# A change to a kernel

A Trainium2 kernel in raw Bass. Each change is traced through the code before it is run; then its result is given, and at the end why.

## The inputs

From the reference program:

~~~python
D_MODEL = 1024
BATCH = 1
SEQ = 256
DEPTH = 2
GRID_W = 64
MEM_LEN = 256
HEAD_DIM = 64
DA_HEADS = 4
DA_VDIM = 2 * HEAD_DIM
DA_QK = DA_HEADS * 2 * HEAD_DIM
DA_V = DA_HEADS * DA_VDIM
Q_BLOCK = 128
NA_HEADS = 8
NA_W = NA_HEADS * HEAD_DIM
NA_WIN_ROWS = 8
NA_WIN_COLS = 16
NA_QCOLS = 16
NA_KCOLS = 32
SC_W = 512
SC_K = 3
N_BRANCH = 3
BRANCH_W = 512
IN_SPLITS = (DA_QK, DA_QK, DA_V, NA_W, NA_W, NA_W, SC_W, SC_W, SC_W, N_BRANCH * D_MODEL)
IN_COLS = 7680
XA_HEADS = 4
XA_DIM = D_MODEL // XA_HEADS
D_FF = 2816
FFN_K = 3
ROPE_THETA = 10000.0
LN_EPS = 1e-5
D_MIX = D_MODEL
GLA_HEADS = 4
GLA_DK = 64
GLA_DV = 128
GLA_QK = GLA_HEADS * GLA_DK
GLA_WIDTH = GLA_HEADS * GLA_DV
GLA_LOWRANK = 16
GLA_TAU = 16.0
GLA_CHUNK = 64
SSD_HEADS = 8
SSD_HEADDIM = 64
SSD_WIDTH = SSD_HEADS * SSD_HEADDIM
SSD_GROUPS = 2
SSD_STATE = 64
SSD_BC = SSD_GROUPS * SSD_STATE
SSD_CONV = 4
SSD_CONV_DIM = SSD_WIDTH + 2 * SSD_BC
SSD_CHUNK = 128
D_FF_2 = 3584
N_EXPERTS = 8
TOP_K = 2
EPS = 1e-6
def setup_inputs(seed=0):
    out = dict(first_inputs(seed))
    for name, value in second_inputs(seed + 1).items():
        if name != "x":
            out[name + "_2"] = value
    return out
def setup_inputs(seed=0):
    import zlib
    import numpy as np
    out = dict(_drawn_inputs(seed))
    spreads = {}
    factors = {'lam_q1': 3.766,
     'lam_q2': 4.191,
     'lam_k2': 5.825,
     'subln_g': 8.0,
     'rpb': 8.0,
     'ffn_conv_b': 7.385,
     'norm1_w_2': 3.745,
     'gla_a_b_2': 5.076,
     'gla_norm_w_2': 8.0,
     'conv_b_2': 6.269,
     'ssd_norm_w_2': 26.762,
     'norm2_w_2': 3.473,
     'final_norm_w_2': 23.072,
     'd_skip_2': 30.057}
    for name, (base, spread) in spreads.items():
        noise = np.random.default_rng([zlib.crc32(name.encode()), seed]).standard_normal(out[name].shape)
        drawn = base * np.exp(spread * noise) if base else spread * noise
        out[name] = __import__('jax').numpy.asarray(drawn.astype(out[name].dtype))
    for name, factor in factors.items():
        out[name] = (out[name] * factor).astype(out[name].dtype)
    return out
~~~

## The kernel

This version passes the check below. Parts that the changes do not touch are left out, as marked.

~~~python
import math
from contextlib import ExitStack, contextmanager
import numpy as np
import concourse.bass as bass
from concourse import mybir
F32 = mybir.dt.float32
F32R = mybir.dt.float32r
ALU = mybir.AluOpType
ACT = mybir.ActivationFunctionType
AX = mybir.AxisListType
P = 128
TOK = 256
D = 1024
KD = D // P
DEPTH = 2
ALPHA = (2.0 * DEPTH) ** 0.25
SLOTS = 9
CH = 2048
# ... lines 19 to 33 left out
SLOT_OF = (4, 3, 1, 0)
# ... lines 35 to 38 left out
    def __init__(self, eng, own, given=()):
        self.eng, self.own, self.last = eng, own, own
        self.here, self.followed = {s.name: 1 for s in given}, set()
    def now(self, sem):
        return self.here.get(sem.name, 0)
    def bump(self, sem, by=1):
        self.followed.add(sem.name)
        self.here[sem.name] = self.here.get(sem.name, 0) + by
    def next(self, sem, by=1):
        self.bump(sem, by)
        return self.now(sem)
    def count(self, sem):
        self.last = sem if sem is not None else self.own
        self.bump(self.last)
        return self.last
# ... lines 54 to 63 left out
C_ID, C_ROT, C_COS, C_SIN, C_TRI, C_BAN, C_DIAG, C_WIN, C_HALF, C_EPS1, C_EPS2, C_ONE, C_IOTA = (
    0, 128, 256, 512, 768, 896, 1024, 1152, 1216, 1218, 1219, 1220, 1221)
C_LIVE = C_IOTA + P
C_ALL = C_LIVE + 1
# ... lines 68 to 105 left out
def program(nc, io):
    w_in, w_branch, w_mix, xa_q, xa_kv, xa_o, ffn_in, ffn_out = (
        io[n] for n in ("w_in", "w_branch", "w_mix_out", "xa_q", "xa_kv", "xa_o", "ffn_w_in", "ffn_w_out"))
    with ExitStack() as ctx:
# ... lines 110 to 113 left out
        def sem(name):
            return ctx.enter_context(nc.semaphore(name))
        def tiles(ap, k):
            return ap.rearrange("p (k t) -> p k t", k=k)
        def spread(ap, k):
            return ap.rearrange("p (o t) -> p o t", o=1).broadcast_to([P, k, ap.shape[1]])
# ... lines 120 to 122 left out
        xT = sb("xT", KD, TOK)
        work = sb("work", 2 * CH)
        yT = tiles(work[:, 0:CH], KD)
        merged = tiles(work[:, CH:2 * CH], KD)
        bias = work[:, 0:3072].rearrange("p (h j c) -> p h j c", h=8, j=6)
# ... lines 128 to 139 left out
        const = sb("const", C_ALL)
        ones = sb("ones", P)
# ... lines 142 to 144 left out
        std = sb("std", TOK)
# ... lines 146 to 149 left out
        eln = sb("eln", 24)
# ... lines 151 to 164 left out
        with ExitStack() as loads:
            with ExitStack() as twin:
                xs = [in_scope(twin, n, KD, TOK, dt=F32R) for n in ("xs_hi", "xs_lo")]
# ... lines 168 to 189 left out
        highs = [chunk_high[:, :], ring_low[:, 5, :], ring_low[:, 2, :]]
# ... lines 191 to 195 left out
        def ring(s):
            return ring_head[:, s, :] if s < 6 else ring_tail[:, s - 6, :]
# ... lines 198 to 201 left out
        eps1, eps2, one = (const[:, c:c + 1] for c in (C_EPS1, C_EPS2, C_ONE))
        banks = ctx.enter_context(nc.psum_tensor("bank", [P, 8, 512], F32))
        bank = [banks[:, b, :] for b in range(8)]
# ... lines 205 to 221 left out
        stats = std[:, 0:48].rearrange("p (j q s) -> p j q s", j=2, q=4)
        moments = std[:, 48:52].rearrange("p (j c) -> p j c", j=2)
        dev, rinv, shift = (std[:, c:c + 2] for c in (52, 54, 56))
        xn = tiles(flat[:, 0:CH], 2)
        xn_pieces = flat[:, 0:CH].rearrange("p (j a h c) -> p j a h c", j=2, a=2, h=2)
        mix_banks, xa_banks, ffn_banks = (((4, 5), (6, 7)), (4, 6, 5, 7)), (((4, 5), (6, 7)), (2, 3, 4, 5)), (((0, 1), (3, 4)), (5, 6, 7, 4))
        def feature(k, out_of):
            return bank[out_of[k // 2]][:, (k % 2) * TOK:(k % 2 + 1) * TOK]
        htok = work[:, CH:2 * CH].rearrange("p (t d) -> p t d", t=2)
# ... lines 231 to 234 left out
        slots = const[:, C_IOTA:C_IOTA + P]
        w_loaded = [sem(f"w_loaded{s}") for s in range(6)]
        w_used = [sem(f"w_used{s}") for s in range(6)]
        bank_full = [sem(f"bank_full{b}") for b in range(8)]
        bank_free = [sem(f"bank_free{b}") for b in range(8)]
# ... lines 240 to 246 stand in the diff
        y_turned, x_turned, xn_first, xn_second, x_half = (sem(n) for n in ("y_turned", "x_turned", "xn_first", "xn_second", "x_half"))
        answer_ready = sem("answer_ready")
        mixer_in, peak_ready, exp_ready, probs_ready = (
            sem("mixer_in"), sem("peak_ready"), sem("exp_ready"), sem("probs_ready"))
# ... lines 251 to 260 left out
        down_done, x_hi_ready, x_lo_ready = sem("down_done"), sem("x_hi_ready"), sem("x_lo_ready")
        product_ready, act_hi_ready = ([sem(f"{n}{i}") for i in range(2)] for n in ("product_ready", "act_hi_ready"))
        part_hi, part_done, gate_silu, turn_ready, turned, eact_hi_ready, eact_ready = (sem(n) for n in (
            "part_hi", "part_done", "gate_silu", "turn_ready", "turned", "eact_hi_ready", "eact_ready"))
# ... lines 265 to 277 left out
        chunk_hi, chunk_lo, chunk_done, src_ready, src_hi, src_lo = (
            sem(n) for n in ("chunk_hi", "chunk_lo", "chunk_done", "src_ready", "src_hi", "src_lo"))
# ... lines 280 to 291 left out
        def kpn(w):
            return w.rearrange("(k p) n -> p k n", p=P)
# ... lines 294 to 323 left out
                    split()
                split()
        @block.sync
# ... lines 327 to 333 stand in the diff
                sp.wait_ge(w_used[s], f.now(w_used[s]))
                f.bump(w_used[s])
                if s in held:
                    sp.wait_ge(chunk_done, held.pop(s))
                pieces = pieces if isinstance(pieces, list) else [pieces]
                k, n = pieces[0].shape[1], sum(piece.shape[2] for piece in pieces) if apart is None else NARROW
                dst = tiles(ring(s)[:, 0:k * n], k)
                at = 0
                for piece in pieces:
                    sp.dma_start(dst[:, :, at:at + piece.shape[2]], piece).then_inc(loaded[s], 16)
# ... lines 344 to 351 left out
            for l in range(DEPTH):
                with f.trip(LAYERS[l]):
# ... lines 354 to 360 left out
                    for i, (w, c) in enumerate(parts):
                        load(kpn(w)[:, :, c * CW:(c + 1) * CW], SLOT_OF[i % 4])
                        if (l, i) == (0, 1):
                            sp.dma_start(const[:, C_ROT:C_HALF], io["const"][:, C_ROT:C_HALF]).then_inc(const_in, 16)
# ... lines 365 to 400 left out
        def _(pool):
# ... lines 402 to 408 left out
            for l in range(DEPTH):
                src = io["rpb"][l].rearrange("h j i -> (h j i)")
# ... lines 411 to 418 left out
            for l in range(DEPTH):
                with f.trip(LAYERS[l]):
                    pool.wait_ge(x_ready, f.now(x_ready) + 1)
                    f.bump(x_ready, 3)
                    pool.wait_ge(x_lo_ready, 4 + 12 * l)
                    pool.dma_start(par[:, :], io["par1"][l]).then_inc(par_in, 16)
                    for side in range(2):
                        for h in range(8):
                            at = io["windows"][l, :, h, 1 - side:7 - side, 63:127]
                            src = bass.AP(at.tensor, at.offset, [[8 * 7 * 127 - 1, 64], [127, 6], [1, 64]])
                            pool.wait_ge(chunk_done, CHUNKS * l + 3 + (8 * side + h) * 10 // 16)
                            pool.dma_start(bias[64 * side:64 * side + 64, h], src).then_inc(bias_in, 16)
# ... lines 431 to 434 left out
            pool.wait_ge(x_ready, f.now(x_ready) + 1)
            f.bump(x_ready)
            for l in range(DEPTH):
                pool.dma_start(par2[l], io["par2"][l]).then_inc(par2_in, 16)
                pool.dma_start(kb[0:16, 2 + l, :], io["gla_a_w_2"][l]).then_inc(par2_in, 16)
                pool.dma_start(kb[16:17, 2 + l, :], io["gla_a_b_2"][l]).then_inc(par2_in, 16)
            pool.dma_start(eln[:, 0:8], io["fin"]).then_inc(par2_in, 16)
# ... lines 442 to 445 left out
        def _(pe):
            f = Follow(pe, tensor_step, free)
            spent = []
            def mm(out, lhsT, rhs, start, stop, done=None, **kw):
                ins = nc.tensor.matmul(out, lhsT, rhs, start=start, stop=stop, **kw)
                if done is not None:
                    ins.then_inc(f.count(done), 1)
                elif spent:
                    ins.then_inc(f.count(w_used[spent.pop()]), 1)
            def open_bank(b):
                pe.wait_ge(bank_free[b], f.now(bank_free[b]))
                f.bump(bank_free[b])
# ... lines 458 to 460 left out
                elif t % 2 == 0:
                    pe.wait_ge(pieces, f.next(pieces))
            pieces_in = {x_hi_ready.name: 0, x_lo_ready.name: 0}
# ... lines 464 to 472 stand in the diff
                released = max(n for n, (p, t, j) in enumerate(order) if p < 2)
                for n, (p, t, j) in enumerate(order):
                    if before is not None:
                        before(p, t, j)
                    w, y, cols, out = wl if p == 2 else wh, x[p == 1], slice(j * P, (j + 1) * P), bank[b][:, j * TOK:(j + 1) * TOK]
                    lhsT, rhs = (y[:, t, cols], w[:, t, :]) if turned else (w[:, t, cols], y[:, t, :])
                    if n == released:
                        nc.tensor.matmul(out, lhsT, rhs, start=False, stop=False, skip_group_check=True).then_inc(chunk_done, 1)
                    else:
                        end = n == len(order) - 1
                        mm(out, lhsT, rhs, n == 0, end, bank_full[b] if end else None, skip_group_check=True)
# ... lines 484 to 496 stand in the diff
                open_bank(b)
                wh, wl = tiles(high[:, 0:n], KD), tiles(ring_low[:, at, 0:n], KD)
                for t in range(KD):
                    for p in range(3):
                        lhsT, rhs = (wh, wh, wl)[p][:, t, :], xs[p == 1][:, t, :]
# ... lines 502 to 507 left out
            def modulation(at, folds, first, full=False):
                for n in folds:
                    for j in range(2):
                        ins = nc.tensor.matmul(bank[at][:, 2 * (n - first) + j:2 * (n - first) + j + 1], fold(n)[:, j * P:(j + 1) * P], one,
                                               start=True, stop=True)
                if full:
# ... lines 514 to 523 stand in the diff
                    mm(bank[at][:, 0:TOK], ones[:, :], squares[:, t, :], t == 0, t == KD - 1, var_ready if t == KD - 1 else None)
            def flipped(out, src, done=None):
                ins = nc.tensor.transpose(out, src, ident)
                if done is not None:
                    ins.then_inc(f.count(done), 1)
                elif spent:
                    ins.then_inc(f.count(w_used[spent.pop()]), 1)
            def piece_turned(q, into):
                for j in range(2):
# ... lines 533 to 541 stand in the diff
                        for j in range(2):
                            flipped(feature(k, out_of)[:, j * P:(j + 1) * P], xn[:, j, k * P:(k + 1) * P], x_turned if k % 2 and j else None)
            def idle_products(n, b=7):
                for _ in range(n):
                    nc.tensor.matmul(bank[b][:, :], zeros[:, 0:P], zeros[:, :], start=True, stop=True)
            def norm_var(at=4, idle=(5, 8), rest=None, b=7):
                idle_products(idle[0], b)
                for q in range(4):
                    var_piece(q, at)
                if rest is not None:
                    rest()
                idle_products(idle[1], b)
            def turn_probs(u, n):
# ... lines 555 to 557 left out
                for i in range(n):
                    ins = nc.tensor.transpose(bank[b][:, i * P:(i + 1) * P], probs[:, u % 2, i * P:(i + 1) * P], ident)
                ins.then_inc(f.count(bank_full[b]), 1)
            def probs_turned(u):
                pe.wait_ge(bank_free[4 + u % 2], f.now(bank_free[4 + u % 2]))
            def ffn(which, n, cover=None, summed_pair=None):
# ... lines 564 to 571 left out
                def first():
# ... lines 573 to 601 left out
                def down(p, step):
# ... lines 603 to 607 left out
                    for t, m in [(t, m) for m in range(KD) for t in range(2)] if final else [(t, m) for t in range(2) for m in range(KD)]:
# ... lines 609 to 617 left out
                               ffn_summed if (t, m % 2) == (1, 1) else None, skip_group_check=True)
                            if (t, m % 2) == (1, 1) and m > 1 and summed_pair is not None:
                                summed_pair(m // 2 - 1)
                        else:
# ... lines 622 to 639 stand in the diff
                            pe.wait_ge(const_in, 16)
                            for j in (0, 2, 1, 3):
                                open_bank(j)
                                mm(bank[j][:, :], rot, (qa, ka)[j // 2][:, 2 * (j % 2):2 * (j % 2) + 2, :], True, True, bank_full[j])
                    def fill(u):
                        for k in fills(u):
                            three(6 + k % 2, 6 + k, xs, turned=k in (4, 5))
# ... lines 647 to 691 left out
                    def late(sem, value, t0):
                        def before(p, t, j):
# ... lines 694 to 698 left out
                    def piece_within(n, into):
                        def before(p, t, j):
# ... lines 701 to 788 left out
            for l in range(DEPTH):
# ... lines 790 to 955 left out
                else:
# ... lines 957 to 964 left out
                    for q in range(4):
                        open_bank(4 + q)
                        for i in range(4):
                            ins = nc.tensor.transpose(bank[4 + q][:, i * P:(i + 1) * P],
# ... lines 969 to 1003 left out
                    def turn():
                        pe.wait_ge(turn_ready, f.next(turn_ready))
                        for j in range(ETILES):
                            ins = nc.tensor.transpose(both[:, j, :], eact[:, j * P:(j + 1) * P], ident)
# ... lines 1008 to 1031 left out
                    def experts():
# ... lines 1033 to 1037 left out
                        for e in range(EXPERTS):
# ... lines 1039 to 1060 left out
                            for t in range(2):
                                ins = nc.tensor.transpose(bank[0][:, t * P:(t + 1) * P], weigh[:, t, :], ident)
                            ins.then_inc(f.count(back_full), 1)
# ... lines 1064 to 1069 left out
                    def last_norm():
                        for q in (2, 3, 0, 1):
                            pe.wait_ge(squares_ready, f.next(squares_ready))
                            for t in (2 * q, 2 * q + 1):
                                mm(bank[0][:, 0:TOK], ones[:, :], squares[:, t, :], t == 4, t == 3, var_ready if t == 3 else None)
# ... lines 1075 to 1083 left out
        def _(dve):
            f = Follow(dve, vector_step, free)
            v = nc.vector
            cos2, sin2 = (spread(const[:, c:c + TOK], 2) for c in (C_COS, C_SIN))
            def pairs(b):
                return tiles(bank[b][:, :], 2)
# ... lines 1090 to 1100 stand in the diff
                v.tensor_tensor(ring_low[:, at, 0:n], ring(at)[:, 0:n], highs[i % 3][:, 0:n].bitcast(F32), ALU.subtract).then_inc(chunk_lo, 1)
            def mixer_low(l, i):
                count, at, high, n = mixer_place(l, i)
                dve.wait_ge(chunk_hi, count + 1)
                dve.wait_ge(chunk_lo, count)
                v.tensor_tensor(ring_low[:, at, 0:n], ring(at)[:, 0:n], high[:, 0:n].bitcast(F32), ALU.subtract).then_inc(chunk_lo, 1)
            def normed(src, gains, biases=None, halves=(x_hi, x_lo), covered=None):
                hi, lo = halves
                dve.wait_ge(std_ready, f.next(std_ready))
                v.reciprocal(std[:, :], std[:, :]).then_inc(f.count(inv_ready), 1)
                if covered is not None:
                    covered()
                dve.wait_ge(inv_ready, f.now(inv_ready))
                for k in range(KD):
                    v.scalar_tensor_tensor(yT[:, k, :], src[:, k, :], gains[:, k:k + 1], std[:, :],
                                           ALU.mult, ALU.mult).then_inc(f.count(scaled if k % 2 else vector_step), 1)
                for q in range(4 if biases is not None else 0):
                    dve.wait_ge(x_hi_ready, f.next(x_hi_ready))
                    for k in (2 * q, 2 * q + 1):
                        v.scalar_tensor_tensor(lo[:, k, :], yT[:, k, :], biases[:, k:k + 1], hi[:, k, :].bitcast(F32),
                                               ALU.add, ALU.subtract).then_inc(f.count(x_lo_ready if k % 2 else vector_step), 1)
            def piece_moments(q, into):
                dve.wait_ge(y_turned, f.next(y_turned))
# ... lines 1124 to 1133 stand in the diff
                v.scalar_tensor_tensor(shift, moments[:, :, 0], -1.0, rinv, ALU.mult, ALU.mult).then_inc(f.count(inv_ready), 1)
            def first_normalised(into):
                dve.wait_ge(inv_ready, f.now(inv_ready))
                for h in range(2):
                    v.tensor_scalar(xn_pieces[:, 0, :, h, :], pairs(into[0][h]), rinv[:, 0:1], shift[:, 0:1],
                                    ALU.mult, ALU.add).then_inc(f.count(xn_first), 1)
            def lows(gains, biases, out_of, halves):
                hi, lo = halves
                for q in range(4):
                    dve.wait_ge(x_hi_ready, f.next(x_hi_ready))
                    if q < 2:
                        for k in (2 * q, 2 * q + 1):
                            v.tensor_scalar(xT[:, k, :], feature(k, out_of), gains[:, k:k + 1], biases[:, k:k + 1],
                                            ALU.mult, ALU.add).then_inc(f.count(vector_step), 1)
                        dve.wait_ge(f.last, f.now(f.last))
                    else:
                        kept_in = (x_half, x_ready)[q - 2]
                        dve.wait_ge(kept_in, f.next(kept_in))
                    part = slice(2 * q, 2 * q + 2)
                    v.tensor_tensor(lo[:, part, :], xT[:, part, :], hi[:, part, :].bitcast(F32), ALU.subtract).then_inc(f.count(x_lo_ready), 1)
            def mods_take(n, l, at, width, b):
                column = at if l else 0
                dve.wait_ge(mods_full, n)
                v.tensor_copy(mods[:, l, at:at + width], bank[b][:, column:column + width]).then_inc(mods_taken, 1)
            def fold_down(n):
                w = tiles(ring_tail[:, n % 3, :], KD)
                dve.wait_ge(mod_scaled, n + 1)
                v.tensor_tensor(w[:, 0:4, :], w[:, 0:4, :], w[:, 4:8, :], ALU.add).then_inc(fold_step, 1)
                dve.wait_ge(fold_step, 2 * n + 1)
                v.tensor_tensor(w[:, 0:2, :], w[:, 0:2, :], w[:, 2:4, :], ALU.add).then_inc(fold_step, 1)
                dve.wait_ge(fold_step, 2 * n + 2)
                v.tensor_tensor(fold(n), w[:, 0, :], w[:, 1, :], ALU.add).then_inc(folded, 1)
            def residual(n, b, done):
                v.scalar_tensor_tensor(yT[:, 2 * n:2 * n + 2, :], xT[:, 2 * n:2 * n + 2, :], ALPHA, pairs(b),
                                       ALU.mult, ALU.add).then_inc(f.count(done), 1)
            def peaks(u, scale, add=None):
# ... lines 1170 to 1172 left out
                if add is None:
                    v.tensor_scalar(s, pairs(b), -scale, None, ALU.mult).then_inc(f.count(bank_free[b]), 1)
                else:
                    v.scalar_tensor_tensor(s, pairs(b), -scale, add, ALU.mult, ALU.subtract).then_inc(f.count(bank_free[b]), 1)
                dve.wait_ge(f.last, f.now(f.last))
                v.tensor_reduce(peak[:, b, :], s, AX.X, ALU.min).then_inc(f.count(peak_ready), 1)
            def normalise(u, difference):
# ... lines 1180 to 1184 left out
                if difference:
# ... lines 1186 to 1189 left out
                    v.scalar_tensor_tensor(p[:, 0, :], p[:, 0, :], total[:, b, 0:1], p[:, 1, :], ALU.mult, ALU.add).then_inc(f.count(probs_ready), 1)
# ... lines 1191 to 1193 left out
            def split_low(which, i, n, order=None):
                dve.wait_ge(ffn_hi, ffn_base[which] + (i if order is None else order) + 1)
                if i == 3 * n - 1:
                    dve.wait_ge(ffn_done, ffn_base[which] + i + 2 - DEPTH_HI)
                v.tensor_tensor(ffn_low(i, n), ring(ffn_slot(i, n)), w_hi[:, i % DEPTH_HI, :].bitcast(F32), ALU.subtract).then_inc(ffn_lo, 1)
            def dense(which, form, n, first, folds):
                def side(d):
                    for k in range(due(d - 2, folds), due(d - 1, folds)):
                        fold_down(first + k)
                def finish(p, i):
                    dve.wait_ge(up_full[p], f.next(up_full[p]))
                    dve.wait_ge(silu_ready[p], f.next(silu_ready[p]))
                    v.tensor_tensor(act[:, p, :, :], silu[:, p, :, :], pairs(2 * p + 1), ALU.mult).then_inc(f.count(product_ready[p]), 1)
# ... lines 1207 to 1219 stand in the diff
                        dve.wait_ge(par_in, f.next(par_in, 16))
                        lv = par[:, A_LAMV:A_LAMV + 256].rearrange("p (a b d) -> p a b d", a=2, b=2)
                        v.tensor_tensor(tiles(scores[:, 0, 0:128], 2), lv[:, :, 0, :], lv[:, :, 1, :], ALU.mult).then_inc(f.count(vector_step), 1)
                        v.tensor_tensor(lam[:, 5:6], par[:, A_SUB:A_SUB + 1], par[:, A_LAM1:A_LAM1 + 1], ALU.mult).then_inc(f.count(vector_step), 1)
                        dve.wait_ge(f.last, f.now(f.last))
                        v.tensor_reduce(lam[:, 0:2], tiles(scores[:, 0, 0:128], 2), AX.X, ALU.add).then_inc(f.count(lam_dot), 1)
                        dve.wait_ge(lam_exp, f.next(lam_exp))
                        v.scalar_tensor_tensor(lam[:, 4:5], lam[:, 3:4], lam[:, 2:3], par[:, A_LAM0:A_LAM0 + 1],
                                               ALU.subtract, ALU.subtract).then_inc(f.count(vector_step), 1)
                    for c in range(6):
# ... lines 1230 to 1234 left out
                        if c == 5:
                            f.bump(bank_full[4], 11)
# ... lines 1237 to 1241 left out
                        if c == 4:
                            dve.wait_ge(const_in, 16)
                            for j in (0, 2, 1, 3):
                                src, tmp = (qa, ka)[j // 2][:, 2 * (j % 2):2 * (j % 2) + 2, :], tiles(scores[:, 0, :], 2)
                                dve.wait_ge(bank_full[j], f.next(bank_full[j]))
                                v.tensor_tensor(tmp, pairs(j), sin2, ALU.mult).then_inc(f.count(bank_free[j]), 1)
                                v.tensor_tensor(src, src, cos2, ALU.mult).then_inc(f.count(vector_step), 1)
                                dve.wait_ge(f.last, f.now(f.last))
                                v.tensor_tensor(src, src, tmp, ALU.add).then_inc(f.count(vector_step if j < 2 else mixer_in), 1)
                                dve.wait_ge(f.last, f.now(f.last))
                                if j < 2:
                                    for m in range(2):
                                        v.tensor_scalar(qhalf[0][m][:, 2 * j:2 * j + 2, :], src, half[m], None, ALU.mult).then_inc(f.count(vector_step), 1)
# ... lines 1255 to 1310 left out
                    for n in range(4):
                        for br in range(3):
# ... lines 1313 to 1317 left out
                            dst = merged[:, 2 * n:2 * n + 2, :] if br == 0 else tiles(scores[:, c % 2, :], 2)
# ... lines 1319 to 1445 left out
            for l in range(DEPTH):
# ... lines 1447 to 1598 left out
                for j in range(4):
                    ins = v.scalar_tensor_tensor(merged[:, 4 + j, :], merged[:, 4 + j, :], p2[:, B_SN + j:B_SN + j + 1], bank[3][:, 0:TOK],
# ... lines 1601 to 1626 left out
                else:
# ... lines 1628 to 1741 left out
                    with dve.If(dve.value_load(crowded[0:1, 0:1], min_val=0, max_val=1) > 0):
                        v.tensor_scalar(picks[:, :, 0:2], picks[:, :, 0:2], -float(P), None, ALU.add).then_inc(f.count(vector_step), 1)
# ... lines 1744 to 1755 left out
        def _(eng):
            f = Follow(eng, scalar_step, free)
            a = nc.scalar
            def take(b, dst, src=None):
                eng.wait_ge(bank_full[b], f.next(bank_full[b]))
                a.copy(dst, tiles(bank[b][:, :], 2) if src is None else src).then_inc(f.count(bank_free[b]), 1)
            def split_high(which, i, n):
# ... lines 1763 to 1766 left out
                a.copy(w_hi[:, i % DEPTH_HI, :], ring(s)).then_inc(ffn_hi, 1)
            loads = [0] * 6
            def high_part(l, i):
                n, at = (4 if 30 <= i < 42 else 8) * CW, SLOT_OF[i % 4]
                loads[at] += 16
                eng.wait_ge(w_loaded[at], loads[at])
                if i >= 3:
                    eng.wait_ge(chunk_done, CHUNKS * l + i - 2)
                elif l:
                    eng.wait_ge(*((folded, 12 * l), (down_done, 10 * l + 1), (ffn_summed, 4 * l - 3))[i])
                a.copy(highs[i % 3][:, 0:n], ring(at)[:, 0:n]).then_inc(chunk_hi, 1)
            def mixer_high(l, i):
                count, at, high, n = mixer_place(l, i)
                loads[at] += 32 if i == 3 else 16
                eng.wait_ge(w_loaded[at], loads[at])
                if i >= 3:
                    eng.wait_ge(chunk_done, count - 2)
                elif l:
                    eng.wait_ge(*((folded, 48), (down_done, 34), (ffn_summed, 9))[i])
# ... lines 1786 to 1795 stand in the diff
                for q in range(4):
                    if q == 0 or each:
                        eng.wait_ge(before, f.next(before))
                    a.activation(squares[:, 2 * q:2 * q + 2, :], src[:, 2 * q:2 * q + 2, :], ACT.Square).then_inc(f.count(squares_ready), 1)
                    for at_piece, hide in between:
                        if at_piece == q:
                            hide()
                if covered[0] is not None:
                    covered[0]()
                eng.wait_ge(var_ready, f.next(var_ready))
                a.activation(std[:, :], bank[at][:, 0:TOK], ACT.Sqrt, bias=eps).then_inc(f.count(std_ready), 1)
                if covered[1] is not None:
# ... lines 1808 to 1818 stand in the diff
            def outputs(dst, gains, biases, out_of, pieces, done, qs=range(4), fresh=True):
                for q in qs:
                    if fresh:
                        eng.wait_ge(x_turned, f.next(x_turned))
                    for k in (2 * q, 2 * q + 1):
                        ins = a.activation(dst[:, k, :], feature(k, out_of), ACT.Identity, bias=biases[:, k:k + 1], scale=gains[:, k:k + 1])
                    ins.then_inc(f.count(done if q == 3 else pieces), 1)
            def biased(dst, biases, pieces, done):
                for q in range(4):
                    eng.wait_ge(scaled, f.next(scaled))
                    for k in (2 * q, 2 * q + 1):
                        ins = a.activation(dst[:, k, :], yT[:, k, :], ACT.Identity, bias=biases[:, k:k + 1])
                    ins.then_inc(f.count(done if q == 3 else pieces), 1)
            def scale_part(n):
                w = tiles(ring_tail[:, n % 3, :], KD)
                eng.wait_ge(ada_loaded[n % 3], 16 * (n // 3 + 1))
                for k in range(KD):
                    ins = a.activation(w[:, k, :], w[:, k, :], ACT.Copy, scale=cond[:, k:k + 1])
                ins.then_inc(mod_scaled, 1)
            def dense(which, silu_of, n, first, folds):
# ... lines 1839 to 1849 left out
                f.bump(down_done, n - 1)
            def exps(u):
                b = u % 2
                eng.wait_ge(peak_ready, f.next(peak_ready))
                for m in range(2):
                    ins = a.activation(probs[:, b, m * TOK:(m + 1) * TOK], scores[:, b, m * TOK:(m + 1) * TOK], ACT.Exp,
                                       bias=peak[:, b, m:m + 1], scale=-1.0, accum_out=total[:, b, m:m + 1])
                ins.then_inc(f.count(exp_ready), 1)
            def probs_out(u, n, whole):
                b, qt = 4 + u % 2, u % 2
                dst = probsT[:, n % 2, :, :, qt * P:(qt + 1) * P]
                if whole:
# ... lines 1862 to 1875 stand in the diff
                    f.bump(bank_free[4])
                    high_part(l, 3)
                    high_part(l, 4)
                    eng.wait_ge(lam_dot, f.next(lam_dot))
                    a.activation(lam[:, 2:4], lam[:, 0:2], ACT.Exp).then_inc(f.count(lam_exp), 1)
                    for i in range(5, 9):
                        high_part(l, i)
                    for u in range(18):
                        if u < 16:
                            exps(u)
                        for k in fills(u):
                            b, i, c = 6 + k % 2, k % 2, 6 + k
                            if k < 2:
                                eng.wait_ge(bank_full[b], f.next(bank_full[b]))
                                for m in range(2):
                                    a.activation(qhalf[1][m][:, 2 * i:2 * i + 2, :], tiles(bank[b][:, :], 2), ACT.Copy,
                                                 scale=half[m]).then_inc(f.count(bank_free[b] if m else scalar_step), 1)
# ... lines 1893 to 1910 left out
                        if u == 10:
                            eng.wait_ge(f.last, f.now(f.last))
                            a.activation(ka[:, :, :], ka[:, :, :], ACT.Sqrt, bias=eps1, scale=float(D // P)).then_inc(f.count(sub_std), 1)
# ... lines 1914 to 1938 left out
                    affine = par[:, A_LNG:A_LNG + 8], par[:, A_LNB:A_LNB + 8], mix_banks[1]
# ... lines 1940 to 1975 left out
                    affine = par[:, A_LNG + 8:A_LNG + 16], par[:, A_LNB + 8:A_LNB + 16], xa_banks[1]
# ... lines 1977 to 1989 left out
                    affine = par[:, A_LNG + 16:A_LNG + 24], par[:, A_LNB + 16:A_LNB + 24], ffn_banks[1]
# ... lines 1991 to 2000 left out
            for l in range(DEPTH):
# ... lines 2002 to 2006 left out
                def conv_first(c):
                    dst, raw = ((qb, hc), (qb, hc), (ka, kb))[c]
# ... lines 2009 to 2011 left out
                    for i in range(2):
                        w = B_CW + 18 + 2 * c + i
                        ins = a.activation(dst[:, at + i, :], bank[c][:, i * TOK:(i + 1) * TOK], ACT.Identity,
                                           bias=par2[l][:, B_CB + 2 * c + i:B_CB + 2 * c + i + 1], scale=par2[l][:, w:w + 1])
# ... lines 2016 to 2088 left out
                else:
# ... lines 2090 to 2112 left out
                    def outputs():
                        for n in range(2):
                            a.copy(ye_hi[:, n * 512:(n + 1) * 512], bank[4 + n]).then_inc(ye_ready, 1)
# ... lines 2116 to 2184 left out
def columns(vector):
    v = np.asarray(vector)
    return np.moveaxis(v.reshape(-1, P), 0, 1)
def rows(vector):
    return np.broadcast_to(np.asarray(vector).reshape(1, -1), (P, np.asarray(vector).size))
BIG = ["w_in", "w_branch", "w_mix_out", "xa_q", "xa_kv", "xa_o", "ffn_w_in", "ffn_w_out", "ada_w_2", "w_in_2", "gla_a_w_2",
       "w_out_2", "ffn_w_gate_2", "ffn_w_up_2", "ffn_w_down_2", "router_w_2"]
def parts_of_widening(w):
    w = np.asarray(w)[0].reshape(EXPERTS, 2, WK, P, STEPS, EC)
    return w.transpose(0, 4, 1, 3, 2, 5).reshape(EXPERTS, 2 * STEPS, P, CH)
def parts_of_down(w):
    w = np.asarray(w)[0].reshape(EXPERTS, 2 * STEPS, 2, P, D)
# ... lines 2197 to 2203 stand in the diff
    arrays["moe_w_down_2"] = parts_of_down(i["moe_w_down_2"])
    arrays["gla_a_b_2"] = np.asarray(i["gla_a_b_2"]).reshape(DEPTH, 1, -1)
    arrays["const"] = constants()
    arrays["eln"] = np.concatenate([columns(i["emb_ln_g"]), columns(i["emb_ln_b"]), columns(i["c_2"])], axis=1)
    arrays["fin"] = np.ascontiguousarray(columns(i["final_norm_w_2"]))
    par1 = np.zeros((DEPTH, P, A_ALL), np.float32)
    par2 = np.zeros((DEPTH, P, B_ALL), np.float32)
    for l in range(DEPTH):
        init = 0.8 - 0.6 * math.exp(-0.3 * l)
        taps = np.concatenate([np.asarray(i["ffn_conv_w"])[l], np.asarray(i["ffn_conv_b"])[l][None]], axis=0)
        par1[l, :, A_LNG:A_LNG + 24] = columns(np.asarray(i["ln_g"])[l])
        par1[l, :, A_LNB:A_LNB + 24] = columns(np.asarray(i["ln_b"])[l])
        par1[l, :, A_SUB:A_SUB + 1] = columns(np.asarray(i["subln_g"])[l])
        par1[l, :, A_SCW:A_SCW + 12] = columns(np.asarray(i["sc_conv_w"])[l])
# ... lines 2218 to 2222 left out
        for at, value in ((B_N1, columns(np.asarray(i["norm1_w_2"])[l])), (B_N2, columns(np.asarray(i["norm2_w_2"])[l])),
                          (B_ADA, columns(np.asarray(i["ada_b_2"])[l])), (B_AB, columns(np.asarray(i["gla_a_b_2"])[l])),
                          (B_GN, columns(np.asarray(i["gla_norm_w_2"])[l])), (B_CW, columns(np.asarray(i["conv_w_2"])[l])),
                          (B_CB, columns(np.asarray(i["conv_b_2"])[l])), (B_DTB, rows(np.asarray(i["dt_bias_2"])[l])),
                          (B_ALOG, rows(np.asarray(i["a_log_2"])[l])),
                          (B_DS, columns(np.repeat(np.asarray(i["d_skip_2"])[l], 64))),
# ... lines 2229 to 2235 left out
def kernel(**inputs):
# ... lines 2237 to 2239 left out
    arrays = layout(inputs)
    io = {n: nc.dram_tensor(f"in_{n}", a.shape, F32, kind="ExternalInput").ap() for n, a in arrays.items()}
    io["out"] = nc.dram_tensor("outT", (D, TOK), F32, kind="ExternalOutput").ap()
    io["windows"] = nc.dram_tensor("windows", (DEPTH, 64, 8, 7, 127), F32, kind="Internal").ap()
# ... lines 2244 to 2246 left out
~~~

## The check

Each version is built for the chip and then run in the instruction-level simulator with its race detector on. The run must end, and the outputs must be finite and agree with the reference within bounds. A version can fail by a data race, a semaphore race, a deadlock, NaN or inf, wrong values, a read of memory that it has not written, or a refusal by the build. The simulator fills memory that was never written with NaN and refuses most reads of bytes that still belong to an earlier tile.

## Change 1, to the kernel above

~~~diff
--- before.py
+++ after.py
@@ -240,7 +240,7 @@
         tensor_step, vector_step, scalar_step, pool_step = (sem(n + "_step") for n in ("tensor", "vector", "scalar", "pool"))
         inputs_in, mem_in, par_in, bias_in, par2_in = (sem(n) for n in ("inputs_in", "mem_in", "par_in", "bias_in", "par2_in"))
         windows_out, const_in = sem("windows_out"), sem("const_in")
-        x_ready, mean_ready, centred = sem("x_ready"), sem("mean_ready"), sem("centred")
+        x_ready, first_in, second_in = sem("x_ready"), sem("first_in"), sem("second_in")
         x_pieces = sem("x_pieces")
         squares_ready, var_ready, std_ready = sem("squares_ready"), sem("var_ready"), sem("std_ready")
         summed, added, inv_ready, scaled = (sem(n) for n in ("summed", "added", "inv_ready", "scaled"))
@@ -327,7 +327,9 @@
         def _(sp):
             f = Follow(sp, tensor_step, free)
             held = {}
-            for dst, src in ((yT, kpn(io["xT"])), (eln[:, :], io["eln"]), (const[:, 0:C_ROT], io["const"][:, 0:C_ROT]),
+            sp.dma_start(htok[:, 0, :], io["x"][0:P, :]).then_inc(first_in, 16)
+            sp.dma_start(htok[:, 1, :], io["x"][P:TOK, :]).then_inc(second_in, 16)
+            for dst, src in ((eln[:, :], io["eln"]), (const[:, 0:C_ROT], io["const"][:, 0:C_ROT]),
                              (const[:, C_HALF:C_ALL], io["const"][:, C_HALF:C_ALL])):
                 sp.dma_start(dst, src).then_inc(inputs_in, 16)
             def load(pieces, s, loaded=w_loaded, apart=None):
@@ -464,9 +466,12 @@
             def pieces_of(ready):
                 pieces_in[ready.name] += 1
                 return pieces_in[ready.name]
-            def three(b, i, x, k=KD, turned=False, order=None, before=None, mixer=False):
+            def three(b, i, x, k=KD, turned=False, order=None, before=None, mixer=False, early=False):
                 count, at, high = mixer_place(l, i)[0:3] if mixer else (CHUNKS * l + i, SLOT_OF[i % 4], highs[i % 3])
-                pe.wait_ge(chunk_lo, count + 1)
+                if early:
+                    pe.wait_ge(chunk_hi, count + 1)
+                else:
+                    pe.wait_ge(chunk_lo, count + 1)
                 open_bank(b)
                 wh, wl = tiles(high[:, 0:k * CW], k), tiles(ring_low[:, at, 0:k * CW], k)
                 order = order or [(p, t, j) for j in range(2) for t in range(k) for p in range(3)]
@@ -484,13 +489,15 @@
                 spent.append(at)
             def passes(ts, ps=(0, 1, 2)):
                 return [(p, t, j) for p in ps for t in ts for j in range(2)]
-            def three_normed(b, i, mixer=False):
+            def three_normed(b, i, mixer=False, early=False):
                 def before(p, t, j):
+                    if early and (p, t, j) == (2, 0, 0):
+                        pe.wait_ge(chunk_lo, 1)
                     ready = (x_hi_ready, x_lo_ready, None)[p]
                     if ready is not None and t % 2 == 0 and j == 0:
                         pe.wait_ge(ready, pieces_of(ready))
-                three(b, i, xs, order=passes(range(KD), (0,)) + passes(range(6), (2,)) + passes(range(KD), (1,)) + passes((6, 7), (2,)),
-                      before=before, mixer=mixer)
+                order = passes(range(KD), (0,)) + passes(range(6), (2,)) + passes(range(KD), (1,)) + passes((6, 7), (2,))
+                three(b, i, xs, order=passes(range(KD), (0, 1, 2)) if early else order, before=before, mixer=mixer, early=early)
             def narrow(b):
                 count, at, high, n = mixer_place(l, 3)
                 pe.wait_ge(chunk_lo, count + 1)
@@ -514,10 +521,6 @@
                     ins.then_inc(mods_full, 1)
             def taken(b):
                 pe.wait_ge(bank_free[b], f.now(bank_free[b]))
-            def mean_piece(q, at=5):
-                for t in (2 * q, 2 * q + 1):
-                    mm(bank[at][:, 0:TOK], ones[:, :], yT[:, t, :], t == 0, t == KD - 1,
-                       mean_ready if t == KD - 1 else None)
             def var_piece(q, at=4):
                 pe.wait_ge(squares_ready, f.next(squares_ready))
                 for t in (2 * q, 2 * q + 1):
@@ -533,9 +536,9 @@
                     for t in range(2):
                         at = (q // 2) * TOK + t * P
                         flipped(bank[into[j][q % 2]][:, at:at + P], yT[:, 2 * q + t, j * P:(j + 1) * P], y_turned if j and t else None)
-            def turned_back(out_of):
+            def turned_back(out_of, first=(0, 1)):
                 for q in range(4):
-                    if q < 2:
+                    if q in first:
                         pe.wait_ge(xn_first, f.next(xn_first))
                         pe.wait_ge(xn_second, f.next(xn_second))
                     for k in (2 * q, 2 * q + 1):
@@ -622,18 +625,17 @@
                             mm(out, lo[:, t, cols], act_hi[:, p, t, :], False, False, down_done if last else None, skip_group_check=True)
                     spent.append(ffn_slot(i, n))
                 ffn_steps(up, down, n)
-            pe.wait_ge(inputs_in, f.next(inputs_in, 64))
+            pe.wait_ge(inputs_in, f.next(inputs_in, 48))
             pe.wait_ge(pool_step, f.next(pool_step))
-            for q in range(4):
-                mean_piece(q)
-            norm_var()
+            idle_products(12, 1)
+            turned_back(ffn_banks[1], (0, 2))
             for l in range(DEPTH):
                 with f.trip(LAYERS[l]):
                     if l:
                         pe.wait_ge(mods_taken, l)
                     for c in range(6):
                         if c == 0:
-                            three_normed(0, 0)
+                            three_normed(0, 0, early=l == 0)
                         else:
                             three(4 if c == 5 else c % 4, c, xs, turned=c in (4, 5))
                         if c == 4:
@@ -1090,11 +1092,6 @@
             def take(b, dst, src=None):
                 dve.wait_ge(bank_full[b], f.next(bank_full[b]))
                 v.tensor_copy(dst, pairs(b) if src is None else src).then_inc(f.count(bank_free[b]), 1)
-            def norm_centre(at=5):
-                dve.wait_ge(mean_ready, f.next(mean_ready))
-                for q in range(4):
-                    y = yT[:, 2 * q:2 * q + 2, :]
-                    v.tensor_tensor(y, y, spread(bank[at][:, 0:TOK], 2), ALU.subtract).then_inc(f.count(centred), 1)
             def low_part(l, i):
                 n, at = (4 if 30 <= i < 42 else 8) * CW, SLOT_OF[i % 4]
                 dve.wait_ge(chunk_hi, CHUNKS * l + i + 1)
@@ -1124,10 +1121,10 @@
                 for j in range(2):
                     src = bank[into[j][q % 2]][:, (q // 2) * TOK:(q // 2 + 1) * TOK]
                     v.bn_stats(stats[:, j, q, :], src).then_inc(f.count(vector_step), 1)
-            def inverted():
+            def inverted(width=24):
                 dve.wait_ge(f.last, f.now(f.last))
                 for j in range(2):
-                    v.bn_aggr(moments[:, j, :], std[:, 24 * j:24 * j + 24]).then_inc(f.count(var_ready if j else vector_step), 1)
+                    v.bn_aggr(moments[:, j, :], std[:, 24 * j:24 * j + width]).then_inc(f.count(var_ready if j else vector_step), 1)
                 dve.wait_ge(std_ready, f.next(std_ready))
                 v.reciprocal(rinv, dev).then_inc(f.count(vector_step), 1)
                 dve.wait_ge(f.last, f.now(f.last))
@@ -1207,13 +1204,22 @@
                     dve.wait_ge(act_hi_ready[p], f.next(act_hi_ready[p]))
                     v.tensor_tensor(act_lo[:, p, :, :], act[:, p, :, :], act_hi[:, p, :, :].bitcast(F32), ALU.subtract).then_inc(f.count(act_ready[p]), 1)
                 dense_steps(lambda i: split_low(which, i, n), form, finish, n, side)
-            dve.wait_ge(inputs_in, f.next(inputs_in, 64))
-            norm_centre()
+            for j, tokens_in in enumerate((first_in, second_in)):
+                dve.wait_ge(tokens_in, f.next(tokens_in, 16))
+                for h in range(2):
+                    v.bn_stats(stats[:, j, h, :], htok[:, j, 512 * h:512 * h + 512]).then_inc(f.count(vector_step), 1)
+            inverted(12)
+            dve.wait_ge(inv_ready, f.now(inv_ready))
+            for h in range(2):
+                v.tensor_scalar(xn[:, 0, 512 * h:512 * h + 512], htok[:, 0, 512 * h:512 * h + 512], rinv[:, 0:1], shift[:, 0:1],
+                                ALU.mult, ALU.add).then_inc(f.count(xn_first), 1)
+            dve.wait_ge(w_loaded[SLOT_OF[0]], 16)
+            v.tensor_copy(highs[0], ring(SLOT_OF[0])).then_inc(chunk_hi, 1)
+            dve.wait_ge(inputs_in, f.next(inputs_in, 48))
+            lows(eln[:, 0:8], eln[:, 8:16], ffn_banks[1], xs)
             low_part(0, 0)
-            normed(yT, eln[:, 0:8], eln[:, 8:16], xs)
             low_part(0, 1)
             low_part(0, 2)
-            f.bump(x_ready)
             for l in range(DEPTH):
                 with f.trip(LAYERS[l]):
                     def mix_lambda():
@@ -1786,10 +1792,6 @@
                 else:
                     eng.wait_ge(*((folded, 24), (down_done, 21), (ffn_summed, 5))[i])
                 a.copy(high[:, 0:n], ring(at)[:, 0:n]).then_inc(chunk_hi, 1)
-            def kept(biases):
-                for k in range(KD):
-                    ins = a.activation(xT[:, k, :], yT[:, k, :], ACT.Identity, bias=biases[:, k:k + 1])
-                ins.then_inc(f.count(x_ready), 1)
             def norm(eps, src, before, each=True, at=4, covered=(None, None), more=False, same=False, between=()):
                 if not same:
                     a.preload_act_table(ACT.Sqrt)
@@ -1808,11 +1810,13 @@
                     covered[1]()
                 if not more:
                     a.preload_act_table(ACT.Silu if eps is eps2 else ACT.Exp)
-            def second_normalised(eps, into):
+            def second_deviation(eps):
                 a.preload_act_table(ACT.Sqrt)
                 eng.wait_ge(var_ready, f.next(var_ready))
                 a.activation(dev, moments[:, :, 1], ACT.Sqrt, bias=eps).then_inc(f.count(std_ready), 1)
                 eng.wait_ge(inv_ready, f.next(inv_ready))
+            def second_normalised(eps, into):
+                second_deviation(eps)
                 for h in range(2):
                     a.activation(xn_pieces[:, 1, :, h, :], tiles(bank[into[1][h]], 2), ACT.Identity, bias=shift[:, 1:2],
                                  scale=rinv[:, 1:2]).then_inc(f.count(xn_second), 1)
@@ -1862,14 +1866,20 @@
                     take(b, dst.rearrange("p m t q -> p (m t) q"), tiles(bank[b][:, :], 4))
                 else:
                     take(b, dst[:, 0, :, :], tiles(bank[b][:, 0:2 * P], 2))
-            eng.wait_ge(inputs_in, f.next(inputs_in, 64))
+            eng.wait_ge(inputs_in, f.next(inputs_in, 48))
             a.activation(cond[:, :], eln[:, 16:24], ACT.Silu).then_inc(f.count(cond_ready), 1)
-            high_part(0, 0)
-            norm(eps1, yT, centred, covered=(lambda: high_part(0, 1), None))
-            biased(xs[0], eln[:, 8:16], x_hi_ready, x_hi_ready)
+            loads[SLOT_OF[0]] += 16
+            second_deviation(eps1)
+            for h in range(2):
+                a.activation(xn[:, 1, 512 * h:512 * h + 512], htok[:, 1, 512 * h:512 * h + 512], ACT.Identity, bias=shift[:, 1:2],
+                             scale=rinv[:, 1:2]).then_inc(f.count(xn_second), 1)
+            affine = eln[:, 0:8], eln[:, 8:16], ffn_banks[1]
+            outputs(xs[0], *affine, x_hi_ready, x_hi_ready)
+            outputs(xT, *affine, x_half, x_ready, (2, 3), False)
+            a.preload_act_table(ACT.Exp)
+            eng.wait_ge(chunk_hi, 1)
+            high_part(0, 1)
             high_part(0, 2)
-            kept(eln[:, 8:16])
-            f.bump(inv_ready)
             for l in range(DEPTH):
                 with f.trip(LAYERS[l]):
                     f.bump(bank_full[4])
@@ -2197,7 +2207,7 @@
     return w.transpose(0, 1, 3, 2, 4).reshape(EXPERTS, 2 * STEPS, P, CH)
 def layout(i):
     arrays = {n: np.ascontiguousarray(i[n]) for n in BIG}
-    arrays["xT"] = np.ascontiguousarray(np.asarray(i["x"])[0].T)
+    arrays["x"] = np.ascontiguousarray(np.asarray(i["x"])[0])
     arrays["memT"] = np.ascontiguousarray(np.asarray(i["mem"])[0].T)
     for n in ("moe_w_gate_2", "moe_w_up_2"):
         arrays[n] = parts_of_widening(i[n])
~~~

### Trace

1. Hunks in order.
- Semaphores: `mean_ready`, `centred` go; `first_in`, `second_in` come.
- SP: `yT` load goes; two DMAs fill `htok[:, 0, :]` and `htok[:, 1, :]` (`work` columns 2048 to 4095). `inputs_in` totals 48.
- PE `three`: `early` waits on `chunk_hi` instead of `chunk_lo`.
- PE `three_normed`: `early` moves the `chunk_lo` wait to `(2, 0, 0)` and orders passes 0, 1, 2.
- PE: `mean_piece` goes; `turned_back` gets `first`.
- PE prologue: `idle_products(12, 1)`, then `turned_back(ffn_banks[1], (0, 2))` on banks 5, 6, 7, 4; c = 0 is early in layer 0.
- DVE: `norm_centre` goes; `inverted(width)`.
- DVE prologue: `bn_stats`, `inverted(12)`, half of `xn`, `highs[0]`, `lows`, three `low_part`.
- ACT: `kept` goes; `second_deviation` is split out; the prologue uses it, fills `xn[:, 1]`, then `outputs` to `xs[0]` and `xT`, and skips `high_part(0, 0)`.
- Host: `arrays["x"]` untransposed, [256, 1024].

2. Inputs. Do the counts match? Three DMAs of 16 remain on `inputs_in`: `eln`, `const[:, 0:C_ROT]`, `const[:, C_HALF:C_ALL]`, so 48. `eps1` is column 1218, beyond `C_HALF` = 1216; `ident` presumably is `C_ID` 0 to 127. ACT and PE wait for 48 before using either. Each token half has its own semaphore and a wait of 16, the full count that the Trainium skill says is needed before all data has landed. Closed.

3. Statistics. `stats` is [P, 2, 4, 6]; h = 0, 1 fill `std` columns 24j to 24j+11, from 512 tokens' features each. `inverted(12)` aggregates exactly those 12. It first waits on `f.last`, `vector_step` after four increments. `var_ready` 1 (DVE) lets ACT write `dev`; `std_ready` 1 returns to DVE; `inv_ready` 1 opens ACT and DVE. The removed `f.bump(inv_ready)` on ACT is replaced by `f.next(inv_ready)` in `second_deviation`. No unread column is aggregated.

4. `xn` and the transposes. DVE writes `xn[:, 0, 0:512]`, then 512 to 1023, `xn_first` 1, 2. ACT does the same for row 1, `xn_second` 1, 2. PE at q = 0 waits 1 and 1 and reads columns 0 to 255; q = 1 reads 256 to 511, still half 0; q = 2 waits 2 and 2 and reads 512 to 767; q = 3 reads the rest. Every column is written before its read. What `flat` shares its bytes with is left out.

5. Banks. q = 0 to 3 land in 5, 6, 7, 4, and `x_turned` rises after both j. ACT reads bank q only after `x_turned` q+1. DVE reads banks 5 and 6 only after `x_hi_ready` 1 and 2, when ACT has finished with them; banks 7 and 4 are read again only by ACT. The Trainium skill says two engines reading one bank × quadrant collide; here they never meet. Bank 4 is next written by PE at c = 5, after `x_lo_ready` 4, which follows `x_ready` and so every read. The idle products use bank 1 on the same PE queue. Closed.

6. Counts of x. `outputs(xs[0], ...)` raises `x_hi_ready` to 4. `outputs(xT, ..., (2, 3), False)` raises `x_half` to 1 and `x_ready` to 1. `lows` waits `x_hi_ready` 1 to 4, `x_half` 1, `x_ready` 1, and raises `x_lo_ready` to 4. Pool's `x_ready` 1 and `x_lo_ready` 4 still hold. DVE's removed `f.bump(x_ready)` is now its `f.next`. `squares_ready` and `scaled` lose both sides together. No cycle: DVE's `lows` needs ACT, which needs PE, which needs only `xn` and the inputs.

7. `htok` overlaps `bias` (`work` columns 0 to 3071). Could Pool's bias load overwrite tokens still being read? It waits for `x_lo_ready` 4, downstream of both engines' `xn` writes. Closed.

8. `chunk_hi`. DVE waits `w_loaded[4]` 16, copies slot 4 into `highs[0]`, increment 1. ACT adds `loads[4] += 16` by hand and waits `chunk_hi` 1 before its own increments 2 and 3. Ordered.

9. Early c = 0, by hand. PE waits `chunk_hi` 1. Order is 16 products of p = 0 (n 0 to 15), 16 of p = 1 (16 to 31), 16 of p = 2 (32 to 47). `pieces_of` consumes `x_hi_ready` 1 to 4, then `x_lo_ready` 1 to 4. `released` is the largest n with p < 2, so 31, which carries `.then_inc(chunk_done, 1)`. At n = 32 comes `pe.wait_ge(chunk_lo, 1)`. The low operand `wl` is guarded.

10. But what does `chunk_done` 1 license? `high_part`: `if i >= 3: eng.wait_ge(chunk_done, CHUNKS * l + i - 2)`, then `a.copy(highs[i % 3][:, 0:n], ring(at)[:, 0:n])`. For l = 0, i = 3 it waits for 1 and overwrites `highs[0]`. The other reader of `highs[0]` is DVE's `low_part(0, 0)`: `v.tensor_tensor(ring_low[:, at, 0:n], ring(at)[:, 0:n], highs[i % 3][:, 0:n].bitcast(F32), ALU.subtract).then_inc(chunk_lo, 1)`. Before, PE waited for `chunk_lo` 1 before any product, so `chunk_done` 1 implied that this read was over. Now n = 31 needs `chunk_hi` 1, `x_hi_ready` 4 and `x_lo_ready` 4, but not `chunk_lo` 1; DVE raises `x_lo_ready` 4 in `lows`, ahead of `low_part(0, 0)`.

11. Does another wait order ACT's write after that read? ACT's sequence after `x_ready`: table preload, `chunk_hi` 1, `high_part(0, 1)` (`w_loaded[3]`), `high_part(0, 2)` (`w_loaded[1]`), `f.bump(bank_full[4])` (bookkeeping only), `high_part(0, 3)` with `w_loaded[0]` 16 and `chunk_done` 1. Slot 0 is a first load, so its `w_loaded` carries nothing from DVE. None of these follows `chunk_lo` 1. In time, ACT's preload and two copies of 2048 elements probably give DVE room to finish, so the values may come out right; but the engines are independent and no semaphore carries that order.

12. Other reuse. `highs[1]` and `highs[2]` are refilled at i = 4 and 5 on `chunk_done` 2 and 3, whose producers are non-early `three` calls that waited for `chunk_lo` 2 and 3. Only `highs[0]` is exposed.

13. Forecast. Counts, banks and statistics close. The fault is the write-after-read on `chunk_high`: ACT's `high_part(0, 3)` against DVE's `low_part(0, 0)`, unordered because `chunk_done` now precedes the `chunk_lo` wait. The race detector should report it as a data race.

Verdict before the run: it fails with a data race (chance of passing: 13 in 100).

### Result

The version failed with a data race.

~~~text
RaceCondition: Single-core race (core 0)
WRITE(chunk_high) without proper synchronization with prior op READ(chunk_high) which is DVE instruction #20, but this WRITE is only synchronized with DVE instructions through #19.
Prior Instruction I-26497 : DVE TensorTensor wait:S[chunk_hi]>=1 out=[dt.float32r@ring_low_set+8192:[[12288, 128], [1, 2048]]] in=[dt.float32@ring_head_set+8192:[[12288, 128], [1, 2048]], dt.float32@chunk_high_set:[[2048, 128], [1, 2048]]] op=AluOpType.subtract  update:S[chunk_lo]++1
Current Instruction I-31738 : ACT TensorCopy wait:S[chunk_done]>=1 out=[dt.float32r@chunk_high_set:[[2048, 128], [1, 2048]]] in=[dt.float32@ring_head_set:[[12288, 128], [1, 2048]]]  update:S[chunk_hi]++1
~~~

## Trying a fix

Step 10 found this fault: the read, DVE #20, is `low_part(0, 0)`; the write, ACT I-31738, is `high_part(0, 3)`. Through #19 means the last increment of `x_lo_ready` in `lows`. Moving the `chunk_lo` wait before product 31 restores what `chunk_done` promises every waiter.

~~~diff
--- before.py
+++ after.py
@@ -492,5 +492,5 @@
             def three_normed(b, i, mixer=False, early=False):
                 def before(p, t, j):
-                    if early and (p, t, j) == (2, 0, 0):
+                    if early and (p, t, j) == (1, KD - 1, 1):
                         pe.wait_ge(chunk_lo, 1)
                     ready = (x_hi_ready, x_lo_ready, None)[p]
~~~

Product 31 is `(1, 7, 1)`, so its `chunk_done` increment now follows `chunk_lo` 1, and ACT's refill follows the DVE read. The low products from 32 stay guarded. DVE needs only `chunk_hi` 1 after `lows`, so no cycle arises, and no count changes; 31 products still start early. The remaining risk is a second fault behind the first, such as a hazard on `flat` in left-out lines or a value out of bounds. Chance of passing: 88 in 100.

The patched version passed the check.

The pass bears out the cause: with product 31 held for `chunk_lo` 1, the race is gone and no second fault shows in the simulator; the patched version was not run on a chip. The patch cures the fault. It gives up only the early start of product 31, since products 0 to 30 still need no `chunk_lo`. A wait for `chunk_lo` 1 on ACT before `high_part(l, 3)` in layer 0 is another place, not tested.

## Why change 1 failed

The deciding rule is the code's semaphore order: a buffer may be refilled only after waits that together follow every earlier read of it on the other engines. Before the change, the `chunk_lo` wait at the head of `three` protected these lines. The Trainium skill's big-picture page calls unsynchronised access by independent engines a real hazard, so the values on a chip can come out wrong.

The trace in hindsight. Steps 9 to 11 decided it. Step 6 is false in one clause: "PE, which needs only `xn` and the inputs". PE also passes `pe.wait_ge(pool_step, f.next(pool_step))` before `turned_back`; the outcome is unaffected. Step 3's "512 tokens' features" is loose: each `bn_stats` takes 512 features of each of 128 tokens, and the step's column counts stand. Step 4 left the sharing of `flat` open, and step 2's place of `ident` was presumed; the patched version's pass settles both for the simulator. Step 11's view that the values may come out right was not tested.

To carry over. When a consumer's wait is delayed inside a product chain, check that it still stands before the product that signals buffer reuse, or that the engine that refills the buffer waits for the other reader in another way, because that signal may have been carrying another engine's read of the same buffer.
